# A change to a kernel

A Trainium2 kernel in Tile for eight cores. Each change is traced through the code before it is run; then its result is given, and at the end why.

## The inputs

From the reference program:

~~~python
D_MODEL = 2048
BATCH = 1
SEQ = 512
DEPTH = 1
HEAD_DIM = 128
N_HEADS = D_MODEL // HEAD_DIM
N_HEADS_A = N_HEADS // 2
N_HEADS_B = N_HEADS - N_HEADS_A
WIDTH_A = N_HEADS_A * HEAD_DIM
WIDTH_B = N_HEADS_B * HEAD_DIM
DIL_CONFIGS = ((128, 1), (512, 4), (2048, 16))
DIL_BLOCK = 128
NSA_KV_GROUPS = 2
NSA_HPG = N_HEADS_B // NSA_KV_GROUPS
KV_WIDTH_B = NSA_KV_GROUPS * HEAD_DIM
CMP_BLOCK = 32
CMP_STRIDE = 16
CMP_HIDDEN = 2 * HEAD_DIM
SEL_BLOCK = 64
SEL_TOP_N = 16
SEL_FORCED_LOCAL = 2
SEL_Q_CHUNK = 64
FORCE_BONUS = 1.0e3
WIN_SIZE = 512
WIN_BLOCK = 128
N_GATES = 3
FFN_HIDDEN = -(-(8 * D_MODEL) // (3 * 256)) * 256
RMS_EPS = 1e-6
NEG_INF = -1e30
COL_SIZES = (WIDTH_A, WIDTH_A, WIDTH_A,
             WIDTH_B,
             KV_WIDTH_B, KV_WIDTH_B,
             KV_WIDTH_B, KV_WIDTH_B,
             KV_WIDTH_B, KV_WIDTH_B,
             N_HEADS_B * N_GATES)
P_IN = sum(COL_SIZES)
kernel_name = "hybrid_dilated_nsa_swiglu_block"
def setup_float32(seed: int = 0) -> dict:
    key = jax.random.key(0)
    ks = jax.random.split(key, 20)
    f32 = jnp.float32
    nrm = lambda k, shape, fan_in: jax.random.normal(k, shape, f32) * (fan_in ** -0.5)
    gain = lambda k, shape: 1.0 + 0.02 * jax.random.normal(k, shape, f32)
    return {
        "x": jax.random.normal(ks[0], (BATCH, SEQ, D_MODEL), f32),
        "norm1_g": gain(ks[1], (DEPTH, D_MODEL)),
        "w_in": nrm(ks[2], (DEPTH, D_MODEL, P_IN), D_MODEL),
        "cmp_pe_k": 0.1 * jax.random.normal(ks[3], (DEPTH, CMP_BLOCK, HEAD_DIM), f32),
        "cmp_w1_k": nrm(ks[4], (DEPTH, CMP_BLOCK * HEAD_DIM, CMP_HIDDEN), CMP_BLOCK * HEAD_DIM),
        "cmp_w2_k": nrm(ks[5], (DEPTH, CMP_HIDDEN, HEAD_DIM), CMP_HIDDEN),
        "cmp_pe_v": 0.1 * jax.random.normal(ks[6], (DEPTH, CMP_BLOCK, HEAD_DIM), f32),
        "cmp_w1_v": nrm(ks[7], (DEPTH, CMP_BLOCK * HEAD_DIM, CMP_HIDDEN), CMP_BLOCK * HEAD_DIM),
        "cmp_w2_v": nrm(ks[8], (DEPTH, CMP_HIDDEN, HEAD_DIM), CMP_HIDDEN),
        "grp_norm_a": gain(ks[9], (DEPTH, WIDTH_A)),
        "grp_norm_b": gain(ks[10], (DEPTH, WIDTH_B)),
        "w_out": nrm(ks[11], (DEPTH, WIDTH_A + WIDTH_B, D_MODEL), WIDTH_A + WIDTH_B),
        "norm2_g": gain(ks[12], (DEPTH, D_MODEL)),
        "w_gate": nrm(ks[13], (DEPTH, D_MODEL, FFN_HIDDEN), D_MODEL),
        "w_up": nrm(ks[14], (DEPTH, D_MODEL, FFN_HIDDEN), D_MODEL),
        "w_down": nrm(ks[15], (DEPTH, FFN_HIDDEN, D_MODEL), FFN_HIDDEN),
        "final_g": gain(ks[16], (D_MODEL,)),
    }
def setup_float32(seed=0):
    import zlib
    import numpy as np
    out = dict(_drawn_inputs(seed))
    spreads = {}
    factors = {'norm1_g': 2.71,
     'cmp_pe_k': 8.0,
     'grp_norm_a': 15.389,
     'grp_norm_b': 15.802,
     'norm2_g': 5.2,
     'final_g': 8.433,
     'cmp_pe_v': 3.109}
    for name, (base, spread) in spreads.items():
        noise = np.random.default_rng([zlib.crc32(name.encode()), seed]).standard_normal(out[name].shape)
        drawn = base * np.exp(spread * noise) if base else spread * noise
        out[name] = __import__('jax').numpy.asarray(drawn.astype(out[name].dtype))
    for name, factor in factors.items():
        out[name] = (out[name] * factor).astype(out[name].dtype)
    return out
def setup_inputs():
    return {k: jnp.asarray(v).astype(jnp.bfloat16) for k, v in setup_float32(0).items()}
~~~

## The kernel

This version passes the check below.

~~~python
import numpy as np
import concourse.bass as bass
from concourse import mybir
from concourse.libnrt import (
    PhysicalAddress,
    get_dma_mask_from_physical,
    logical_to_physical_core_id,
)
BF = mybir.dt.bfloat16
F32 = mybir.dt.float32
ACTF = mybir.ActivationFunctionType
ALU = mybir.AluOpType
AX = mybir.AxisListType
S, D, HD = 512, 2048, 128
FF = 5632
FC = FF // 8
NODE = 128
NEG = -1e30
EPS = 1e-6
SCALE = 1.0 / float(np.sqrt(128.0))
C8 = ("core_a", "core_b", "hbm")
def input_shard_spec():
    return {
        "w_gate": (None, None, C8),
        "w_up": (None, None, C8),
        "w_down": (None, C8, None),
        "w_out": (None, None, C8),
        "norm2_g": (None, C8),
        "grp_norm_a": (None, C8),
        "grp_norm_b": (None, C8),
    }
def _tables():
    i = np.arange(1, 17, dtype=np.float64)
    slopes = np.exp2(-8.0 * i / 16).astype(np.float32).astype(np.float64)
    sa, sb = slopes[0::2], slopes[1::2]
    p = np.arange(128)[:, None]
    j = np.arange(512)[None, :]
    d = p + 384 - j
    mult = ((d >= 0) & (d <= 128)).astype(int) + ((d >= 0) & (d % 4 == 0)) + ((d >= 0) & (d % 16 == 0))
    lnm = np.where(mult > 0, np.log(np.maximum(mult, 1)), 0.0)
    t = np.arange(512).reshape(4, 128).T[:, :, None]
    c = np.arange(31)[None, None, :]
    rel = t - (16 * c + 31)
    out = np.zeros((8, 128, 1024 + 124), np.float32)
    for r in range(8):
        out[r, :, 0:512] = np.where(mult > 0, -sa[r] * d + lnm, NEG)
        out[r, :, 512:1024] = np.where(d >= 0, -sb[r] * d, NEG)
        out[r, :, 1024:] = np.where(rel >= 0, -sb[r] * rel, NEG).reshape(128, 124)
    return out
def _plan(node_parity, dests, count):
    phys_of = [logical_to_physical_core_id(lg, node_parity, trn_type="TRN2") for lg in range(NODE)]
    progs = {}
    for lg, ps in enumerate(phys_of):
        taken, writes = 0, []
        for rank in dests(lg % 8):
            pd = phys_of[lg - lg % 8 + rank]
            free = get_dma_mask_from_physical(ps, pd) & ~taken
            mine = [e for e in range(16) if free >> e & 1][:count]
            assert len(mine) == count
            eng = sum(1 << e for e in mine)
            taken |= eng
            writes.append((pd, eng))
        progs[ps] = (lg % 8, writes)
    return progs
def _group(rank):
    return [rank - rank % 4 + i for i in range(4)]
def _send(tc, cc, sem, dests, count, pieces_of_rank):
    plans = {}
    for arm in tc.SwitchCoreId([mybir.EngineType.Pool], n=4 * NODE):
        par = arm.node_id_4 & 1
        if par not in plans:
            plans[par] = _plan(par, dests, count)
        rank, writes = plans[par][arm.pa.phys]
        trs = []
        for pd, eng in writes:
            pa = PhysicalAddress.from_phys(pd)
            pieces = [
                ([src], [bass.Dst(dst, rid=pa.rid, pnc=pa.pnc, write_sem=sem.sem)])
                for src, dst in pieces_of_rank(rank)
            ]
            trs.append(bass.RemoteDMATransfer(dma_engine_mask=eng, pieces=pieces))
        cc.remote_dma_fused(trs)
def _group_send(tc, cc, sem, pieces_of_rank):
    _send(tc, cc, sem, _group, 4, pieces_of_rank)
def _pair_send(tc, cc, sem, flip, pieces_of_rank):
    _send(tc, cc, sem, lambda rank: [rank ^ flip], 8, pieces_of_rank)
def kernel(tc, ins, outs):
    nc = tc.nc
    out = outs[0]
    pid = nc.partition_id()
    r4 = pid % 4
    G8 = [list(range(8))]
    v, s, g, te = nc.vector, nc.scalar, nc.gpsimd, nc.tensor
    tabs_d = nc.inline_tensor(_tables(), "biastabs")
    ident_d = nc.inline_tensor(np.eye(128, dtype=np.float32), "ident32")
    bo = (np.kron(np.eye(16), np.ones((8, 8))) / D).astype(np.float32)
    sel8_d = nc.inline_tensor(np.tile(np.eye(8, dtype=np.float32), (1, 16)), "sel8")
    blk_d = nc.inline_tensor(bo, "blockones")
    with (
        tc.sbuf_pool(name="cst", bufs=1) as cst,
        tc.sbuf_pool(name="ovl", bufs=1) as ovl,
        tc.sbuf_pool(name="wk", bufs=3) as wk,
        tc.sbuf_pool(name="wp", bufs=8) as wp,
        tc.sbuf_pool(name="wn", bufs=5) as wn,
        tc.psum_pool(name="pmm", bufs=2) as pmm,
        tc.psum_pool(name="psc", bufs=2) as psc,
        tc.psum_pool(name="ptp", bufs=2) as ptp,
        tc.psum_pool(name="pac", bufs=2) as pac,
    ):
        T = lambda name, shape, dt=BF: cst.tile(shape, dt, name=name)
        O = lambda name, shape, off, dt=BF: ovl.tile(shape, dt, name=name, offset=off)
        xt = [O(f"xt{i}", [128, 1024], 40960 + 2048 * i) for i in range(4)]
        ident = T("ident", [128, 128], F32)
        identb = T("identb", [128, 128])
        ones32 = T("ones32", [128, 128], F32)
        vec1, vecs = T("vec1", [8, 128]), T("vecs", [128, 128])
        wkv, wqb, wka, wqa, wva = [O(nm, [128, 8, 256], 4096 * i) for i, nm in enumerate(("wkv", "wqb", "wka", "wqa", "wva"))]
        wvs = O("wvs", [128, 8, 134], 20480)
        tabs = T("tabs", [128, 1148], F32)
        w1k, w1v = O("w1k", [128, 8, 256], 57344), O("w1v", [128, 8, 256], 61440)
        w2k, w2v = T("w2k", [128, 2, 128]), T("w2v", [128, 2, 128])
        wo = T("wo", [128, 16, 256])
        wga = [O("wga0", [128, 4, 768], 40960)] + [T(f"wga{i}", [128, 4, 768]) for i in range(1, 4)]
        wgb = [O("wgb0", [128, 4, 640], 47104)] + [T(f"wgb{i}", [128, 4, 640]) for i in (1, 2)] + [O("wgb3", [128, 4, 640], 71680)]
        wdn = O("wdn", [128, 6, D], 0)
        xown = T("xown", [128, 4, 256])
        gf = O("gf", [128, 256], 64768)
        gf8 = O("gf8", [8, 256], 63488)
        sel8 = O("sel8", [8, 128], 64000, F32)
        sel8b = O("sel8b", [8, 128], 64512)
        blk = T("blk", [128, 128], F32)
        x2 = ins["x"][0]
        w_in = ins["w_in"][0].rearrange("(k p) c -> p k c", p=128)
        sy = nc.sync
        flow = []
        def ld(dst, src, depth=4):
            inst = sy.dma_start(out=dst, in_=src)
            if len(flow) >= depth:
                tc.add_manual_dep(
                    inst.ins,
                    flow[-depth].ins.name,
                    mybir.DependencyInfo(mybir.DependencyClass.Sync, mybir.DependencyReason.DATA),
                    reason="bounded prefetch queue",
                )
            flow.append(inst)
        hi3 = (r4 + 1) // 4
        m1, m4 = pid % 2, pid // 4
        bsel = (m1 + m4) % 2
        r2 = r4 // 2
        pr = pid // 2
        def wcol(dst, off, n, step=8):
            for k in range(0, 8, step):
                ld(dst[:, k : k + step, :], w_in[:, bass.ds(bsel * 8 + k, step), bass.ds(off, n)])
        def ldx(i):
            ld(xt[i][:], x2[128 * i : 128 * i + 128, bass.ds(bsel * 1024, 1024)])
        ldx(0)
        s.dma_start(out=ident[:], in_=ident_d[:, :])
        g.memset(vecs[:], 0.0)
        ld(vec1[:], ins["norm1_g"][0].rearrange("(k p) -> k p", p=128)[bass.ds(bsel * 8, 8), :])
        for i in range(1, 4):
            ldx(i)
        s.dma_start(out=vecs[0:2, :], in_=ins["norm2_g"][0].rearrange("(k p) -> k p", p=128))
        s.dma_start(out=vecs[2:3, :], in_=ins["grp_norm_a"][0:1, :])
        s.dma_start(out=vecs[3:4, :], in_=ins["grp_norm_b"][0:1, :])
        s.dma_start(out=vecs[32:64, :], in_=ins["cmp_pe_k"][0])
        s.dma_start(out=vecs[64:96, :], in_=ins["cmp_pe_v"][0])
        wcol(wkv, r4 * 256 + hi3 * 256 + 4096, 256, 4)
        wcol(wqb, pr * 256 + 3072, 256, 4)
        wcol(wvs[:, :, 0:128], r2 * 512 + m4 * 128 + 4864, 128)
        wcol(wvs[:, :, 128:134], pr * 6 + 5632, 6)
        wcol(wka, pr * 256 + 1024, 256, 4)
        ld(tabs[:, 512:1148], tabs_d[bass.ds(pid, 1), :, 512:1148].squeeze(0))
        wcol(wqa, pr * 256, 256, 4)
        wcol(wva, pr * 256 + 2048, 256, 4)
        for w1, nm in ((w1k, "cmp_w1_k"), (w1v, "cmp_w1_v")):
            w1d = ins[nm][0].rearrange("(l p) c -> p l c", p=128)
            for l in (0, 4):
                ld(w1[:, l : l + 4, :], w1d[:, bass.ds(r4 * 8 + l, 4), :], 3)
        ld(tabs[:, 0:512], tabs_d[bass.ds(pid, 1), :, 0:512].squeeze(0), 3)
        for w2, nm in ((w2k, "cmp_w2_k"), (w2v, "cmp_w2_v")):
            ld(w2[:], ins[nm][0].rearrange("(j p) c -> p j c", p=128), 3)
        wov = ins["w_out"][0].rearrange("(k p) c -> p k c", p=128)
        for k in (8, 12, 0, 4):
            ld(wo[:, k : k + 4, :], wov[:, k : k + 4, :], 3)
        ld(xown[:], x2.rearrange("(i p) c -> p i c", p=128)[:, :, bass.ds(pid * 256, 256)], 3)
        ld(blk[:], blk_d[:, :])
        gfv = ins["final_g"].rearrange("(f n) -> f n", f=8)
        ld(gf8[:], gfv)
        ld(sel8[:], sel8_d[:, :])
        def late_loads():
            wgv = ins["w_gate"][0].rearrange("(k p) c -> p k c", p=128)
            wuv = ins["w_up"][0].rearrange("(k p) c -> p k c", p=128)
            for k in range(0, 16, 2):
                w, m = wga[k // 4], k % 4
                ld(w[:, m : m + 2, 0:384], wgv[:, k : k + 2, 0:384], 3)
                ld(w[:, m : m + 2, 384:768], wuv[:, k : k + 2, 0:384], 3)
            for q in range(4):
                ks = slice(4 * q, 4 * q + 4)
                ld(wgb[q][:, :, 0:320], wgv[:, ks, 384:704], 2)
                ld(wgb[q][:, :, 320:384], wuv[:, ks, 640:704], 2)
                ld(wgb[q][:, :, 384:640], wuv[:, ks, 384:640], 2)
            wdv = ins["w_down"][0]
            for j in range(5):
                for c in range(0, D, 1024):
                    ld(wdn[:, j, c : c + 1024], wdv[128 * j : 128 * j + 128, c : c + 1024], 2)
            ld(wdn[0:64, 5, :], wdv[640:704, :], 2)
        v.tensor_copy(identb[:], ident[:])
        v.memset(ones32[:], 1.0)
        mhalf = T("mhalf", [128, 8], F32)
        v.memset(mhalf[:], -0.5)
        onesb = T("onesb", [128, 4])
        v.memset(onesb[:], 0.0)
        v.memset(onesb[:, 0:1], 1.0)
        v.memset(onesb[:, 3:4], 1.0)
        sel16 = T("sel16", [16, 2])
        v.tensor_copy(sel16[:, :], ident[0:16, 0:16].rearrange("p (r a) -> p a r", a=2)[:, :, 0])
        for r in range(1, 8):
            v.tensor_tensor(sel16[:], sel16[:], ident[0:16, 2 * r : 2 * r + 2], op=ALU.add)
        vps = ptp.tile([128, 1024], BF, tag="tp")
        te.transpose(vps[:, 0:8], vec1[:], identb[0:8, 0:8])
        g1c = T("g1c", [128, 8], F32)
        v.tensor_copy(g1c[:], vps[:, 0:8])
        vc = T("vc", [128, 128], F32)
        kT = [T(f"kT{t}", [128, 528]) for t in range(4)]
        vS, vW = T("vS", [128, 4, 128]), T("vW", [128, 4, 128])
        hpr = T("hpr", [128, 4, 124], F32)
        oall = [[T(f"oall{h}{a}", [128, 8, 256]) for a in range(2)] for h in range(2)]
        ssall = [T(f"ssall{h}", [16, 256]) for h in range(2)]
        hall = [T(f"hall{h}", [128, 16, 256]) for h in range(2)]
        s2all = [T(f"s2all{h}", [128, 8, 2], F32) for h in range(2)]
        hxr = [T(f"hxr{h}", [128, 2, 256]) for h in range(2)]
        prec = [oall[h][a] for h in range(2) for a in range(2)]
        fall = [hall[i // 2][:, 8 * (i % 2) : 8 * (i % 2) + 8, :] for i in range(4)]
        R = lambda name, shape, off, dt=BF: O(name, shape, 32768 + off, dt)
        rkv, rqb, rka, rqa = [R(nm, [128, 512], o) for nm, o in (("rkv", 0), ("rqb", 1024), ("rka", 3072), ("rqa", 4096))]
        rvs, rva = R("rvs", [128, 268], 2048), R("rva", [128, 4, 128], 5120)
        rssq = R("rssq", [128, 4], 2688, F32)
        pkv, pqb = O("pkv", [128, 2, 512], 49152), O("pqb", [128, 2, 512], 53760)
        pka, pqa = O("pka", [128, 2, 512], 71680), O("pqa", [128, 2, 512], 73728)
        pva = R("pva", [128, 2, 4, 128], 6144)
        pvs = O("pvs", [128, 2, 4, 67], 55808)
        pairs = [rkv, rqb, rka, rqa, rvs, rva, rssq]
        shared = pairs + kT + [vS, vW, hpr] + oall[0] + oall[1] + ssall + hall + s2all + hxr
        with tc.collective(replica_groups=G8, shared_outs=[b[:] for b in shared], sems=32) as cc:
            sems = list(cc.sems)
            def take():
                return sems.pop(0)
            def bcast(dst, src, **kw):
                sem = take()
                n = cc.remote_dma_broadcast_einops(dst, src, remote_sem=sem, **kw)
                cc.wait_inc(sem, n, acquire=[dst])
            def rsqrt_cols(dst, src, mul, n):
                tmp = wk.tile([128, 8], F32, tag="rsq")
                if mul is None:
                    v.tensor_scalar(tmp[:, 0:n], src, EPS, None, op0=ALU.add)
                else:
                    v.tensor_scalar(tmp[:, 0:n], src, mul, EPS, op0=ALU.mult, op1=ALU.add)
                g.tensor_tensor(dst, tmp[:, 0:n], mhalf[:, 0:n], op=ALU.pow)
            def bcast_cols(dst, cols, n):
                ps = ptp.tile([128, 512], F32, tag="tp")
                for i in range(n):
                    dg = wn.tile([128, 128], F32, tag="dg32")
                    v.tensor_scalar(dg[:], ident[:], cols[:, i : i + 1], None, op0=ALU.mult)
                    te.matmul(ps[:, 128 * i : 128 * i + 128], ones32[:], dg[:], start=True, stop=True)
                v.tensor_copy(dst, ps[:, 0 : 128 * n])
            xT = O("xT", [128, 8, S], 24576)
            ssq = T("ssq", [128, 4], F32)
            rstd = T("rstd", [128, 4], F32)
            rbc = T("rbc", [128, S], F32)
            junk = O("junk", [128, 1024], 65536)
            junk2 = T("junk2", [128, 256])
            kvT = O("kvT", [128, S], 52224)
            kaT, qaT, qbT = T("kaT", [128, S]), T("qaT", [128, S]), T("qbT", [128, S])
            vA = T("vA", [128, 4, 128])
            vsw = O("vsw", [128, 4, 64], 53248)
            gates = T("gates", [128, 4, 3], F32)
            def in_norm(h):
                for i in (2 * h, 2 * h + 1):
                    s.activation(junk[:], xt[i][:], ACTF.Square, accum_out=ssq[:, i : i + 1])
                    ps = ptp.tile([128, 8, 128], BF, tag="tp")
                    for k in range(8):
                        te.transpose(ps[:, k, :], xt[i][:, 128 * k : 128 * k + 128], identb[:])
                    v.tensor_tensor(
                        xT[:, :, 128 * i : 128 * i + 128], ps[:], g1c[:].unsqueeze(2).to_broadcast([128, 8, 128]), op=ALU.mult
                    )
            def pair(flip, pieces, acq):
                sem = take()
                _pair_send(tc, cc, sem, flip, pieces)
                cc.wait_inc(sem, 8, acquire=acq, expected_ns=2500)
            def send_ssq():
                pair(1, lambda rank: [(ssq[:], rssq[:])], [rssq[:]])
            def in_rsq():
                st = wk.tile([128, 4], F32, tag="ro")
                v.tensor_tensor(st[:], ssq[:], rssq[:], op=ALU.add)
                rsqrt_cols(rstd[:], st[:], 1.0 / D, 4)
            def in_bc():
                bcast_cols(rbc[:], rstd[:], 4)
            def part_mm(w, h, ms=(0, 1), ps=None):
                if ps is None:
                    ps = pmm.tile([128, 512], F32, tag="mm")
                for m in ms:
                    for k in range(8):
                        te.matmul(
                            ps[:, 256 * m : 256 * m + 256], w[:, k, 128 * m : 128 * m + 128], xT[:, k, 256 * h : 256 * h + 256],
                            start=k == 0, stop=k == 7,
                        )
                return ps[:].rearrange("p (m t) -> p m t", m=2) if 1 in ms else ps
            def part_copy(ps, part, h):
                s.copy(part[:, :, 256 * h : 256 * h + 256], ps)
            def part_scale(ps, part, h, scl=1.0):
                hs = slice(256 * h, 256 * h + 256)
                v.scalar_tensor_tensor(
                    part[:, :, hs], ps, scl, rbc[:, hs].unsqueeze(1).to_broadcast([128, 2, 256]), op0=ALU.mult, op1=ALU.mult
                )
            def own(part, m, lo, n):
                return part[:].rearrange("p m t -> p (m t)")[:, bass.ds(m * 512 + lo, n)]
            def send_kvp():
                pair(4, lambda rank: [(pkv[:, 1 - rank // 4, :], rkv[:])], [rkv[:]])
            def kv_sum():
                ps = psc.tile([128, 512], F32, tag="sc")
                v.tensor_tensor(ps[:], own(pkv, m4, 0, 512), rkv[:], op=ALU.add)
                v.tensor_tensor(kvT[:], ps[:], rbc[:], op=ALU.mult)
            def send_qb():
                pair(1, lambda rank: [(pqb[:, 1 - rank % 2, :], rqb[:])], [rqb[:]])
            def qb_sum():
                v.tensor_tensor(qbT[:], own(pqb, m1, 0, 512), rqb[:], op=ALU.add)
            def send_a(h):
                hs, hi = slice(256 * h, 256 * h + 256), slice(2 * h, 2 * h + 2)
                def pieces(rank):
                    m = 1 - rank % 2
                    return [
                        (pka[:, m, hs], rka[:, hs]),
                        (pqa[:, m, hs], rqa[:, hs]),
                        (pva[:, m, hi, :].rearrange("p i d -> p (i d)"), rva[:, hi, :].rearrange("p i d -> p (i d)")),
                    ]
                pair(1, pieces, [rka[:, hs], rqa[:, hs], rva[:, hi, :]])
            def a_sum(h):
                hs, hi = slice(256 * h, 256 * h + 256), slice(2 * h, 2 * h + 2)
                v.tensor_tensor(kaT[:, hs], own(pka, m1, 256 * h, 256), rka[:, hs], op=ALU.add)
                v.tensor_tensor(qaT[:, hs], own(pqa, m1, 256 * h, 256), rqa[:, hs], op=ALU.add)
            def va_sum(h):
                hi = slice(2 * h, 2 * h + 2)
                pv = pva[:].rearrange("p m i d -> p (m i d)")[:, bass.ds(m1 * 512 + 256 * h, 256)]
                v.tensor_tensor(
                    vA[:, hi, :].rearrange("p i d -> p (i d)"), pv, rva[:, hi, :].rearrange("p i d -> p (i d)"), op=ALU.add
                )
            def tok(h):
                ps = pmm.tile([128, 512], F32, tag="mm")
                for ii in range(2):
                    i = 2 * h + ii
                    for k in range(8):
                        te.matmul(ps[:, 134 * ii : 134 * ii + 134], xT[:, k, 128 * i : 128 * i + 128], wvs[:, k, :], start=k == 0, stop=k == 7)
                for ii in range(2):
                    i = 2 * h + ii
                    o = 134 * ii
                    s.copy(pvs[:, :, i, 0:64], ps[:, o : o + 128].rearrange("p (m c) -> p m c", m=2))
                    s.copy(pvs[:, :, i, 64:67], ps[:, o + 128 : o + 134].rearrange("p (m c) -> p m c", m=2))
            def send_vsp():
                pair(1, lambda rank: [(pvs[:, 1 - rank % 2, :, :].rearrange("p i c -> p (i c)"), rvs[:])], [rvs[:]])
            def vs_sum():
                st = wk.tile([128, 4, 67], F32, tag="vst")
                flat = st[:].rearrange("p i c -> p (i c)")
                v.tensor_tensor(flat, pvs[:].rearrange("p m i c -> p (m i c)")[:, bass.ds(m1 * 268, 268)], rvs[:], op=ALU.add)
                v.tensor_tensor(st[:], st[:], rstd[:].unsqueeze(2).to_broadcast([128, 4, 67]), op=ALU.mult)
                v.tensor_copy(vsw[:], st[:, :, 0:64])
                gt = wk.tile([128, 4, 3], F32, tag="gt")
                s.activation(gt[:], st[:, :, 64:67], ACTF.Tanh, scale=0.5)
                v.tensor_scalar(gates[:], gt[:], 0.5, 0.5, op0=ALU.mult, op1=ALU.add)
            def va(h):
                ps = pmm.tile([128, 512], F32, tag="mm")
                for ii in range(2):
                    i = 2 * h + ii
                    for k in range(8):
                        te.matmul(
                            ps[:, 256 * ii : 256 * ii + 256], xT[:, k, 128 * i : 128 * i + 128], wva[:, k, :], start=k == 0, stop=k == 7
                        )
                for ii in range(2):
                    i = 2 * h + ii
                    s.activation(
                        pva[:, :, i, :], ps[:, 256 * ii : 256 * ii + 256].rearrange("p (m d) -> p m d", m=2),
                        ACTF.Copy, scale=rstd[:, i : i + 1],
                    )
            def vec_cols():
                vps2 = ptp.tile([128, 1024], BF, tag="tp")
                te.transpose(vps2[:, 0:128], vecs[:], identb[:])
                v.tensor_copy(vc[:], vps2[:, 0:128])
            def send_kv():
                sem = take()
                _group_send(tc, cc, sem, lambda rank: [(kvT[:], kT[rank % 4][:, 0:S])])
                cc.wait_inc(sem, 16, acquire=[t[:, 0:S] for t in kT], expected_ns=2500)
            def send_vs():
                sem = take()
                def pieces(rank):
                    r = rank % 4
                    dst, c = (vS, vW)[r // 2], 64 * (r % 2)
                    return [(vsw[:, i, :], dst[:, i, c : c + 64]) for i in range(4)]
                _group_send(tc, cc, sem, pieces)
                cc.wait_inc(sem, 16, acquire=[vS[:], vW[:]], expected_ns=2500)
            kcmp = T("kcmp", [128, 31])
            vcmp = T("vcmp", [31, 128])
            hh = T("hh", [128, 2, 2, 31])
            kp = T("kp", [128, 2, 8, 31])
            def compress_pe():
                for t in range(2):
                    src = kT[t][:, bass.ds(r4 * 8, 496)].rearrange("p (c l) -> p l c", l=16)[:, 0:8, :]
                    pe = vc[:, bass.ds(r4 * 8 + 32 + 32 * t, 8)].unsqueeze(2).to_broadcast([128, 8, 31])
                    v.tensor_tensor(kp[:, t, :, :], src, pe, op=ALU.add)
            def compress1():
                ps = pac.tile([128, 512], F32, tag="acc")
                for t, w1 in enumerate((w1k, w1v)):
                    for j in range(2):
                        o = (2 * t + j) * 31
                        for l in range(8):
                            te.matmul(ps[:, o : o + 31], w1[:, l, 128 * j : 128 * j + 128], kp[:, t, l, :], start=l == 0, stop=l == 7)
                return ps
            def compress_send(ps):
                hs = O("hs", [128, 124], 70656, F32)
                v.tensor_copy(hs[:], ps[:, 0:124])
                sem = take()
                _group_send(tc, cc, sem, lambda rank: [(hs[:], hpr[:, rank % 4, :])])
                cc.wait_inc(sem, 16, acquire=[hpr[:]], expected_ns=2500)
            def compress2():
                hx = O("hx", [128, 124], 70144, F32)
                v.tensor_reduce(hx[:], hpr[:].rearrange("p r f -> p f r"), axis=AX.X, op=ALU.add)
                th = O("th", [128, 124], 71168, F32)
                s.activation(th[:], hx[:], ACTF.Tanh, scale=0.5)
                return hx, th
            def compress3(hx, th):
                v.tensor_scalar(th[:], th[:], 0.5, 0.5, op0=ALU.mult, op1=ALU.add)
                v.tensor_tensor(hh[:].rearrange("p t j c -> p (t j c)"), hx[:], th[:], op=ALU.mult)
                ps = pac.tile([128, 512], F32, tag="acc")
                for j in range(2):
                    te.matmul(ps[:, 0:31], w2k[:, j, :], hh[:, 0, j, :], start=j == 0, stop=j == 1)
                for j in range(2):
                    te.matmul(ps[0:31, 128:256], hh[:, 1, j, :], w2v[:, j, :], start=j == 0, stop=j == 1)
                s.copy(kcmp[:], ps[:, 0:31])
                s.copy(vcmp[:], ps[0:31, 128:256])
            def score_of(kind, i):
                qs = slice(128 * i, 128 * i + 128)
                if kind == "C":
                    return 31, qbT[:, qs], kcmp[:], tabs[:, 1024 + 31 * i : 1055 + 31 * i], gates[:, i, 0:1]
                n = 128 * (i + 1)
                qT, kk, t0, gate = {
                    "A": (qaT, kaT, 0, None),
                    "S": (qbT, kT[2], 512, gates[:, i, 1:2]),
                    "W": (qbT, kT[3], 512, gates[:, i, 2:3]),
                }[kind]
                t0 += 384 - 128 * i
                return n, qT[:, qs], kk[:, 0:n], tabs[:, t0 : t0 + n], gate
            def Sc(items):
                sps = psc.tile([128, 512], F32, tag="sc")
                rs = wk.tile([128, 4], F32, tag="rs", name="rs", bufs=8)
                o, todo, sts = 0, [], []
                for kind, i in items:
                    n, q, k, tab, gate = score_of(kind, i)
                    te.matmul(sps[:, o : o + n], q, k, start=True, stop=True)
                    todo.append((kind, i, n, sps[:, o : o + n], tab, gate))
                    o += n
                for x, (kind, i, n, sp, tab, gate) in enumerate(todo):
                    sb = wk.tile([128, n], F32, tag="sb", name="sb") if n > 31 else wn.tile([128, n], F32, tag="sbs", name="sbs")
                    nm = wn.tile([128, 1], F32, tag="nm")
                    v.tensor_tensor_reduce(sb[:], sp, tab, -1.0, 1e20 if kind == "C" else 3e38, ALU.add, ALU.min, nm[:])
                    pb = wn.tile([128, n], BF, tag="pb", name="pb", bufs=7) if n > 31 else wn.tile([128, n], BF, tag="pbs", name="pbs")
                    s.activation(pb[:], sb[:], ACTF.Exp, bias=nm[:], scale=-1.0, accum_out=rs[:, x : x + 1])
                    sts.append([kind, i, n, pb, gate])
                return [rs, sts]
            def Dg(grp):
                rs, sts = grp
                m = len(sts)
                if sts[0][0] == "C":
                    v.tensor_scalar(rs[:, 0:m], rs[:, 0:m], 1e-30, None, op0=ALU.max)
                ri = wk.tile([128, 4], F32, tag="ri", name="ri", bufs=8)
                v.reciprocal(ri[:, 0:m], rs[:, 0:m])
                for x, st in enumerate(sts):
                    dg = wp.tile([128, 128], BF, tag="dgb")
                    if st[4] is None:
                        v.tensor_scalar(dg[:], identb[:], ri[:, x : x + 1], None, op0=ALU.mult)
                    else:
                        v.tensor_scalar(dg[:], identb[:], ri[:, x : x + 1], st[4], op0=ALU.mult, op1=ALU.mult)
                    st.append(dg)
            def P(grp):
                pt = ptp.tile([128, 512], F32, tag="tp")
                ptb = wp.tile([128, 512], BF, tag="ptb")
                o = 0
                rows = 128
                for st in grp[1]:
                    kind, i, n, pb, gate, dg = st
                    if kind == "C":
                        rows, n = 31, 128
                        te.matmul(pt[0:31, o : o + 128], pb[:], dg[:], start=True, stop=True)
                    else:
                        for kb in range(i + 1):
                            te.matmul(
                                pt[:, o + 128 * kb : o + 128 * kb + 128], pb[:, 128 * kb : 128 * kb + 128], dg[:], start=True, stop=True
                            )
                    st.append(ptb[0:rows, o : o + n])
                    o += n
                return ptb[0:rows, 0:o], pt[0:rows, 0:o]
            def Pa(grp):
                d, x = P(grp)
                s.copy(d, x)
            def Pv(grp):
                d, x = P(grp)
                v.tensor_copy(d, x)
            def V(sts, defer=False):
                ops = pac.tile([128, 512], F32, tag="acc")
                o = ops[:, 0:128]
                mm = []
                for kind, i, n, pb, gate, dg, ptb in sts:
                    if kind == "C":
                        mm.append((vcmp[:], ptb))
                    else:
                        vt = {"A": vA, "S": vS, "W": vW}[kind]
                        for kb in range(i + 1):
                            mm.append((vt[:, kb, :], ptb[:, 128 * kb : 128 * kb + 128]))
                for j, (l, r) in enumerate(mm):
                    te.matmul(o, l, r, start=j == 0, stop=j == len(mm) - 1)
                kind, i = sts[0][0:2]
                h, a = i // 2, 0 if kind == "A" else 1
                cs = slice(128 * (i % 2), 128 * (i % 2) + 128)
                def evac():
                    s.activation(osq[h][a][:, cs], o, ACTF.Square)
                    v.tensor_scalar(osend[h][a][:, cs], o, vc[:, 2 + a : 3 + a], None, op0=ALU.mult)
                if defer:
                    return evac
                evac()
            hres = [O(f"hres{h}", [128, 2, 256], 65536, F32) for h in range(2)]
            osend = [[O(f"osend{h}{a}", [128, 256], 52224 + 1024 * h + 512 * a) for a in range(2)] for h in range(2)]
            sssend = [T(f"sssend{h}", [2, 256]) for h in range(2)]
            hsend = [O(f"hsend{h}", [128, 2, 256], 54272 + 1024 * h) for h in range(2)]
            s2send = [T(f"s2send{h}", [128, 2], F32) for h in range(2)]
            osq = [[O(f"osq{h}{a}", [128, 256], 56320 + 512 * a) for a in range(2)] for h in range(2)]
            def send_o(h, a):
                bcast(oall[h][a][:], osend[h][a][:], repeat="R p f -> S p R f")
            def send_ss(h):
                ps = pac.tile([128, 512], F32, tag="acc")
                for a in range(2):
                    te.matmul(ps[0:2, 0:256], onesb[:, 2 * a : 2 * a + 2], osq[h][a][:], start=a == 0, stop=a == 1)
                s.copy(sssend[h][:], ps[0:2, 0:256])
                bcast(ssall[h][:], sssend[h][:], repeat="R a f -> S (R a) f")
            def out_rsq(h):
                pss = psc.tile([128, 512], F32, tag="sc")
                for ii in range(2):
                    cs = slice(128 * ii, 128 * ii + 128)
                    te.matmul(pss[:, 2 * ii : 2 * ii + 2], ssall[h][:, cs], sel16[:], start=True, stop=True)
                ro = wk.tile([128, 4], F32, tag="ro")
                rsqrt_cols(ro[:], pss[:, 0:4], 1.0 / 1024, 4)
                return ro
            def out_mm(h, a):
                ps = pmm.tile([128, 512], F32, tag="mm")
                for ii in range(2):
                    cs = slice(128 * ii, 128 * ii + 128)
                    po = ps[:, 256 * ii : 256 * ii + 256]
                    for r in range(8):
                        te.matmul(po, oall[h][a][:, r, cs], wo[:, 8 * a + r, :], start=r == 0, stop=r == 7)
                return ps
            def out_b(h, a, ps, ro):
                for ii in range(2):
                    i = 2 * h + ii
                    v.scalar_tensor_tensor(
                        hres[h][:, ii, :], ps[:, 256 * ii : 256 * ii + 256], ro[:, 2 * ii + a : 2 * ii + a + 1], xown[:, i, :],
                        op0=ALU.mult, op1=ALU.add,
                    )
            def out_a(h, a, ps, ro):
                hb = O(f"hb{h}", [128, 2, 256], 67584 + 1024 * h)
                for ii in range(2):
                    v.scalar_tensor_tensor(
                        hb[:, ii, :], ps[:, 256 * ii : 256 * ii + 256], ro[:, 2 * ii + a : 2 * ii + a + 1], hres[h][:, ii, :],
                        op0=ALU.mult, op1=ALU.add,
                    )
                return hb
            def out_send(h, hb):
                pt = ptp.tile([128, 2, 2, 128], BF, tag="tp")
                for ii in range(2):
                    for j in range(2):
                        te.transpose(pt[:, j, ii, :], hb[:, ii, 128 * j : 128 * j + 128], identb[:])
                for j in range(2):
                    v.tensor_scalar(hsend[h][:, j, :], pt[:, j, :, :].rearrange("p a b -> p (a b)"), vc[:, j : j + 1], None, op0=ALU.mult)
                bcast(hall[h][:].rearrange("p (r a) f -> p r a f", a=2), hsend[h][:], repeat="R p a f -> S p R a f")
                for ii in range(2):
                    s.activation(junk2[:], hb[:, ii, :], ACTF.Square, accum_out=s2send[h][:, ii : ii + 1])
                bcast(s2all[h][:], s2send[h][:], repeat="R p a -> S p R a")
                bcast(hxr[h][:], hb[:], rearrange="R (S p) i n -> S (p R) i n", sizes={"S": 8, "p": 16})
            actT = O("actT", [128, 6, S], 57344)
            rbt = [None, None]
            def ffn_norm(h):
                s2 = wk.tile([128, 2], F32, tag="s2")
                v.tensor_reduce(s2[:], s2all[h][:].rearrange("p r a -> p a r"), axis=AX.X, op=ALU.add)
                r2 = wk.tile([128, 2], F32, tag="r2")
                rsqrt_cols(r2[:], s2[:], 1.0 / D, 2)
                return r2
            def ffn_bc(h, r2):
                rbt[h] = O(f"rb{h}", [128, 256], 69632 + 1024 * h, F32)
                bcast_cols(rbt[h][:], r2, 2)
            def ffn_half(h):
                hs = slice(256 * h, 256 * h + 256)
                def proj(w4, c0):
                    ps = pmm.tile([128, 512], F32, tag="mm")
                    for k in range(16):
                        te.matmul(ps[:, 0:256], w4[k // 4][:, k % 4, c0 : c0 + 128], hall[h][:, k, :], start=k == 0, stop=k == 15)
                    return ps
                def gate_of(pg, n):
                    gg = wk.tile([128, 256], F32, tag="sb", name="gg")
                    v.tensor_tensor(gg[0:n, :], pg[0:n, 0:256], rbt[h][0:n, :], op=ALU.mult)
                    sg = wk.tile([128, 256], F32, tag="pb", name="sg")
                    s.activation(sg[0:n, :], gg[0:n, :], ACTF.Tanh, scale=0.5)
                    v.scalar_tensor_tensor(gg[0:n, :], sg[0:n, :], 1.0, gg[0:n, :], op0=ALU.add, op1=ALU.mult)
                    return gg
                def act_of(gg, pu, j, n):
                    uu = wp.tile([128, 256], F32, tag="ptb", name="uu")
                    v.scalar_tensor_tensor(uu[0:n, :], pu, 0.5, rbt[h][0:n, :], op0=ALU.mult, op1=ALU.mult)
                    v.tensor_tensor(actT[0:n, j, hs], gg[0:n, :], uu[0:n, :], op=ALU.mult)
                def tile_j(j, r2=None):
                    if j == 5:
                        pg = proj(wgb, 256)
                        gg = gate_of(pg, 64)
                        act_of(gg, pg[64:128, 0:256], 5, 64)
                        return
                    w4, g0, u0 = (wga, 128 * j, 384 + 128 * j) if j < 3 else (wgb, 128 * j - 384, 128 * j)
                    pg = proj(w4, g0)
                    if r2 is not None:
                        ffn_bc(h, r2)
                    gg = gate_of(pg, 128)
                    pu = proj(w4, u0)
                    act_of(gg, pu[:, 0:256], j, 128)
                return tile_j
            def down_cols(i, cs):
                if 0 in cs:
                    pbs[i] = O(f"pbuf{i}", [128, D], 24576 + 4096 * i)
                pb = pbs[i]
                for c in cs:
                    ps = pmm.tile([128, 512], F32, tag="mm")
                    for k in range(6):
                        kk = 128 if k < 5 else 64
                        te.matmul(
                            ps[:], actT[0:kk, k, 128 * i : 128 * i + 128], wdn[0:kk, k, 512 * c : 512 * c + 512],
                            start=k == 0, stop=k == 5,
                        )
                    if c % 2:
                        s.copy(pb[:, 512 * c : 512 * c + 512], ps[:])
                    else:
                        v.tensor_copy(pb[:, 512 * c : 512 * c + 512], ps[:])
            def down_send(i):
                pb = pbs[i]
                bcast(prec[i][:], pb[:], rearrange="R (S p) (f n) -> S (p f) R n", sizes={"S": 8, "p": 16, "f": 8})
            def fin_sum(i):
                ps = psc.tile([128, 512], F32, tag="sc")
                te.matmul(ps[:, 0:256], identb[:], hxr[i // 2][:, i % 2, :], start=True, stop=False)
                for r in range(8):
                    te.matmul(ps[:, 0:256], identb[:], prec[i][:, r, :], start=False, stop=r == 7)
                sq = wk.tile([128, 1], F32, tag="sq")
                s.activation(junk2[:], ps[:, 0:256], ACTF.Square, accum_out=sq[:])
                return ps, sq
            def fin_rms(ps, sq):
                p1 = pac.tile([128, 512], F32, tag="acc")
                te.matmul(p1[:, 0:1], blk[:], sq[:], start=True, stop=True)
                rf = wk.tile([128, 1], F32, tag="rf")
                rsqrt_cols(rf[:], p1[:, 0:1], None, 1)
                return ps, rf
            def fin_out(i, ps, rf):
                fs = O(f"fs{i}", [128, 256], 52224 + 512 * i)
                v.scalar_tensor_tensor(fs[:], ps[:, 0:256], rf[:], gf[:], op0=ALU.mult, op1=ALU.mult)
                bcast(fall[i], fs[:], repeat="R p n -> S p R n")
                ov = out[0, 128 * i : 128 * i + 128, :].rearrange("(r t) (f n) -> t f r n", t=16, f=8)
                sy.dma_start(out=ov, in_=fall[i])
            pbs = {}
            def final_gain():
                gps = ptp.tile([128, 512], F32, tag="tp")
                te.matmul(gps[:, 0:256], sel8b[:], gf8[:], start=True, stop=True)
                v.tensor_copy(gf[:], gps[:, 0:256])
            ET = mybir.EngineType
            with tc.manual_schedule(engines={ET.PE, ET.DVE, ET.Activation, ET.Pool}):
                warm = wk.tile([128, 4], F32, tag="ro")
                s.activation(warm[:], mhalf[:, 0:4], ACTF.Square)
                in_norm(0)
                in_norm(1)
                send_ssq()
                kv0 = part_mm(wkv, 0)
                part_copy(kv0, pkv, 0)
                kv1 = part_mm(wkv, 1)
                part_copy(kv1, pkv, 1)
                in_rsq()
                send_kvp()
                in_bc()
                qb0 = part_mm(wqb, 0)
                part_scale(qb0, pqb, 0, SCALE)
                kv_sum()
                qb1 = part_mm(wqb, 1)
                part_scale(qb1, pqb, 1, SCALE)
                send_kv()
                send_qb()
                vec_cols()
                ka0 = part_mm(wka, 0)
                part_scale(ka0, pka, 0)
                qa0 = part_mm(wqa, 0)
                part_scale(qa0, pqa, 0, SCALE)
                qb_sum()
                compress_pe()
                b0 = Sc([("S", 0), ("W", 0)])
                b1 = Sc([("S", 1), ("W", 1)])
                cps = compress1()
                compress_send(cps)
                va(0)
                send_a(0)
                tok(0)
                hx, th = compress2()
                tok(1)
                send_vsp()
                compress3(hx, th)
                ka1 = part_mm(wka, 1, (0,))
                cc_ = Sc([("C", i) for i in range(4)])
                a_sum(0)
                va_sum(0)
                a01 = Sc([("A", 0), ("A", 1)])
                ka1 = part_mm(wka, 1, (1,), ka1)
                vs_sum()
                send_vs()
                Dg(a01)
                Pa(a01)
                Dg(b0)
                Dg(b1)
                a0, a1 = [[x] for x in a01[1]]
                V(a0)
                V(a1)
                send_o(0, 0)
                Pa(b0)
                Pa(b1)
                Dg(cc_)
                qa1 = part_mm(wqa, 1)
                Pa(cc_)
                cm = cc_[1]
                V(b0[1] + [cm[0]])
                V(b1[1] + [cm[1]])
                send_o(0, 1)
                send_ss(0)
                part_scale(ka1, pka, 1)
                part_scale(qa1, pqa, 1, SCALE)
                va(1)
                send_a(1)
                s2 = Sc([("S", 2)])
                w2_ = Sc([("W", 2)])
                Dg(s2)
                Dg(w2_)
                s3 = Sc([("S", 3)])
                w3 = Sc([("W", 3)])
                psa = out_mm(0, 0)
                Pa(s2)
                Pv(w2_)
                Dg(s3)
                Dg(w3)
                v2 = V(s2[1] + w2_[1] + [cm[2]], True)
                Pa(s3)
                Pa(w3)
                ro = out_rsq(0)
                psb = out_mm(0, 1)
                v2()
                out_b(0, 0, psa, ro)
                hb = out_a(0, 1, psb, ro)
                v3 = V(s3[1] + w3[1] + [cm[3]], True)
                out_send(0, hb)
                a_sum(1)
                va_sum(1)
                v3()
                send_o(1, 1)
                late_loads()
                a2 = Sc([("A", 2)])
                a3 = Sc([("A", 3)])
                Dg(a2)
                Dg(a3)
                Pa(a2)
                Pv(a3)
                V(a2[1])
                V(a3[1])
                send_o(1, 0)
                send_ss(1)
                v.tensor_copy(sel8b[:], sel8[:])
                final_gain()
                r2a = ffn_norm(0)
                gu = ffn_half(0)
                gu(0, r2a)
                gu(1)
                ro = out_rsq(1)
                psb = out_mm(1, 1)
                psa = out_mm(1, 0)
                out_b(1, 1, psb, ro)
                hb = out_a(1, 0, psa, ro)
                gu(2)
                out_send(1, hb)
                gu(3)
                gu(4)
                r2b = ffn_norm(1)
                gu(5)
                gu = ffn_half(1)
                gu(0, r2b)
                for j in range(1, 6):
                    gu(j)
                down_cols(0, (0, 1, 2, 3))
                down_send(0)
                st = None
                for i in range(1, 4):
                    down_cols(i, (0,))
                    if st:
                        fin_out(i - 2, *st)
                    down_cols(i, (1, 2))
                    st = fin_sum(i - 1)
                    down_cols(i, (3,))
                    down_send(i)
                    st = fin_rms(*st)
                fin_out(2, *st)
                fin_out(3, *fin_rms(*fin_sum(3)))
~~~

## The check

Each version is built for the chip and then run in the instruction-level simulator with its race detector on. The run must end, and the outputs must be finite and agree with the reference within bounds. A version can fail by a data race, a semaphore race, a deadlock, NaN or inf, wrong values, a read of memory that it has not written, or a refusal by the build. The simulator fills memory that was never written with NaN and refuses most reads of bytes that still belong to an earlier tile. Tile gives a tile its slot at its first write; tiles of one tag take their slots in the order in which the code first writes them, while other ready work may be reordered; a deadlock over slots is found when the kernel is built.

## Change 1, to the kernel above

~~~diff
--- before.py
+++ after.py
@@ -152,23 +152,26 @@
             for k in range(0, 8, step):
                 ld(dst[:, k : k + step, :], w_in[:, bass.ds(bsel * 8 + k, step), bass.ds(off, n)])
         def ldx(i):
-            ld(xt[i][:], x2[128 * i : 128 * i + 128, bass.ds(bsel * 1024, 1024)])
+            flow.append((sy, s)[i % 2].dma_start(out=xt[i][:], in_=x2[128 * i : 128 * i + 128, bass.ds(bsel * 1024, 1024)]))
         ldx(0)
         s.dma_start(out=ident[:], in_=ident_d[:, :])
+        wb = O("wb", [128, 512], 57344)
+        g.memset(wb[:], 0.0)
         g.memset(vecs[:], 0.0)
-        ld(vec1[:], ins["norm1_g"][0].rearrange("(k p) -> k p", p=128)[bass.ds(bsel * 8, 8), :])
-        for i in range(1, 4):
-            ldx(i)
-        s.dma_start(out=vecs[0:2, :], in_=ins["norm2_g"][0].rearrange("(k p) -> k p", p=128))
-        s.dma_start(out=vecs[2:3, :], in_=ins["grp_norm_a"][0:1, :])
-        s.dma_start(out=vecs[3:4, :], in_=ins["grp_norm_b"][0:1, :])
-        s.dma_start(out=vecs[32:64, :], in_=ins["cmp_pe_k"][0])
-        s.dma_start(out=vecs[64:96, :], in_=ins["cmp_pe_v"][0])
+        ldx(1)
+        sy.dma_start(out=vec1[:], in_=ins["norm1_g"][0].rearrange("(k p) -> k p", p=128)[bass.ds(bsel * 8, 8), :])
+        ldx(2)
+        ldx(3)
         wcol(wkv, r4 * 256 + hi3 * 256 + 4096, 256, 4)
         wcol(wqb, pr * 256 + 3072, 256, 4)
         wcol(wvs[:, :, 0:128], r2 * 512 + m4 * 128 + 4864, 128)
         wcol(wvs[:, :, 128:134], pr * 6 + 5632, 6)
+        sy.dma_start(out=vecs[32:64, :], in_=ins["cmp_pe_k"][0])
+        sy.dma_start(out=vecs[64:96, :], in_=ins["cmp_pe_v"][0])
         wcol(wka, pr * 256 + 1024, 256, 4)
+        sy.dma_start(out=vecs[0:2, :], in_=ins["norm2_g"][0].rearrange("(k p) -> k p", p=128))
+        sy.dma_start(out=vecs[2:3, :], in_=ins["grp_norm_a"][0:1, :])
+        sy.dma_start(out=vecs[3:4, :], in_=ins["grp_norm_b"][0:1, :])
         ld(tabs[:, 512:1148], tabs_d[bass.ds(pid, 1), :, 512:1148].squeeze(0))
         wcol(wqa, pr * 256, 256, 4)
         wcol(wva, pr * 256 + 2048, 256, 4)
@@ -238,7 +241,7 @@
         pkv, pqb = O("pkv", [128, 2, 512], 49152), O("pqb", [128, 2, 512], 53760)
         pka, pqa = O("pka", [128, 2, 512], 71680), O("pqa", [128, 2, 512], 73728)
         pva = R("pva", [128, 2, 4, 128], 6144)
-        pvs = O("pvs", [128, 2, 4, 67], 55808)
+        pvs = O("pvs", [128, 2, 4, 67], 40960)
         pairs = [rkv, rqb, rka, rqa, rvs, rva, rssq]
         shared = pairs + kT + [vS, vW, hpr] + oall[0] + oall[1] + ssall + hall + s2all + hxr
         with tc.collective(replica_groups=G8, shared_outs=[b[:] for b in shared], sems=32) as cc:
@@ -274,12 +277,18 @@
             vA = T("vA", [128, 4, 128])
             vsw = O("vsw", [128, 4, 64], 53248)
             gates = T("gates", [128, 4, 3], F32)
+            def heat(n):
+                ps = psc.tile([128, 512], F32, tag="sc")
+                for _ in range(n):
+                    te.matmul(ps[:], wb[:, 0:128], wb[:], start=True, stop=True)
             def in_norm(h):
                 for i in (2 * h, 2 * h + 1):
                     s.activation(junk[:], xt[i][:], ACTF.Square, accum_out=ssq[:, i : i + 1])
                     ps = ptp.tile([128, 8, 128], BF, tag="tp")
                     for k in range(8):
                         te.transpose(ps[:, k, :], xt[i][:, 128 * k : 128 * k + 128], identb[:])
+                    if i < 3:
+                        heat(1)
                     v.tensor_tensor(
                         xT[:, :, 128 * i : 128 * i + 128], ps[:], g1c[:].unsqueeze(2).to_broadcast([128, 8, 128]), op=ALU.mult
                     )
@@ -471,9 +480,13 @@
                     v.tensor_scalar(rs[:, 0:m], rs[:, 0:m], 1e-30, None, op0=ALU.max)
                 ri = wk.tile([128, 4], F32, tag="ri", name="ri", bufs=8)
                 v.reciprocal(ri[:, 0:m], rs[:, 0:m])
+                if sts[0][0] == "C":
+                    v.tensor_tensor(ri[:, 0:m], ri[:, 0:m], gates[:, :, 0], op=ALU.mult)
                 for x, st in enumerate(sts):
                     dg = wp.tile([128, 128], BF, tag="dgb")
-                    if st[4] is None:
+                    if st[0] == "C":
+                        s.activation(dg[:], identb[:], ACTF.Copy, scale=ri[:, x : x + 1])
+                    elif st[4] is None:
                         v.tensor_scalar(dg[:], identb[:], ri[:, x : x + 1], None, op0=ALU.mult)
                     else:
                         v.tensor_scalar(dg[:], identb[:], ri[:, x : x + 1], st[4], op0=ALU.mult, op1=ALU.mult)
@@ -672,6 +685,7 @@
             with tc.manual_schedule(engines={ET.PE, ET.DVE, ET.Activation, ET.Pool}):
                 warm = wk.tile([128, 4], F32, tag="ro")
                 s.activation(warm[:], mhalf[:, 0:4], ACTF.Square)
+                heat(8)
                 in_norm(0)
                 in_norm(1)
                 send_ssq()
@@ -694,46 +708,46 @@
                 part_scale(ka0, pka, 0)
                 qa0 = part_mm(wqa, 0)
                 part_scale(qa0, pqa, 0, SCALE)
-                qb_sum()
+                va(0)
+                send_a(0)
                 compress_pe()
-                b0 = Sc([("S", 0), ("W", 0)])
-                b1 = Sc([("S", 1), ("W", 1)])
                 cps = compress1()
                 compress_send(cps)
-                va(0)
-                send_a(0)
                 tok(0)
-                hx, th = compress2()
                 tok(1)
                 send_vsp()
-                compress3(hx, th)
-                ka1 = part_mm(wka, 1, (0,))
-                cc_ = Sc([("C", i) for i in range(4)])
+                qb_sum()
+                b0 = Sc([("S", 0), ("W", 0)])
                 a_sum(0)
                 va_sum(0)
                 a01 = Sc([("A", 0), ("A", 1)])
+                b1 = Sc([("S", 1), ("W", 1)])
+                hx, th = compress2()
+                ka1 = part_mm(wka, 1, (0,))
+                Dg(a01)
+                compress3(hx, th)
+                Pa(a01)
+                cc_ = Sc([("C", i) for i in range(4)])
                 ka1 = part_mm(wka, 1, (1,), ka1)
-                vs_sum()
-                send_vs()
-                Dg(a01)
-                Pa(a01)
-                Dg(b0)
-                Dg(b1)
                 a0, a1 = [[x] for x in a01[1]]
                 V(a0)
                 V(a1)
                 send_o(0, 0)
+                vs_sum()
+                send_vs()
+                Dg(b0)
+                Dg(b1)
+                Dg(cc_)
                 Pa(b0)
                 Pa(b1)
-                Dg(cc_)
+                Pa(cc_)
+                part_scale(ka1, pka, 1)
                 qa1 = part_mm(wqa, 1)
-                Pa(cc_)
                 cm = cc_[1]
                 V(b0[1] + [cm[0]])
                 V(b1[1] + [cm[1]])
                 send_o(0, 1)
                 send_ss(0)
-                part_scale(ka1, pka, 1)
                 part_scale(qa1, pqa, 1, SCALE)
                 va(1)
                 send_a(1)
@@ -743,25 +757,25 @@
                 Dg(w2_)
                 s3 = Sc([("S", 3)])
                 w3 = Sc([("W", 3)])
+                Dg(s3)
+                Dg(w3)
                 psa = out_mm(0, 0)
                 Pa(s2)
                 Pv(w2_)
-                Dg(s3)
-                Dg(w3)
-                v2 = V(s2[1] + w2_[1] + [cm[2]], True)
                 Pa(s3)
-                Pa(w3)
+                Pv(w3)
                 ro = out_rsq(0)
                 psb = out_mm(0, 1)
-                v2()
+                v2 = V(s2[1] + w2_[1] + [cm[2]], True)
                 out_b(0, 0, psa, ro)
                 hb = out_a(0, 1, psb, ro)
                 v3 = V(s3[1] + w3[1] + [cm[3]], True)
                 out_send(0, hb)
+                v2()
+                v3()
+                send_o(1, 1)
                 a_sum(1)
                 va_sum(1)
-                v3()
-                send_o(1, 1)
                 late_loads()
                 a2 = Sc([("A", 2)])
                 a3 = Sc([("A", 3)])
~~~

### Trace

1. The diff, in its order.
 - `ldx` alternates sy/s queues and appends to `flow` directly, with no bounded wait.
 - New `wb` (ovl 57344, 1024 bytes), memset on Pool. `vec1` and the `vecs` loads go to sy outside `flow`.
 - `pvs` moves from 55808 to 40960 (1072 bytes).
 - New `heat`: tag "sc", matmuls on `wb`. Called in `in_norm` for i<3, and `heat(8)` first.
 - `Dg` for "C": `ri` times `gates[:, :, 0]` on DVE, the diagonal on ACT.
 - First schedule part reordered: `va(0)`, `send_a(0)` and the A scores earlier, `vs_sum`/`send_vs` after `send_o(0, 0)`.
 - Second part: Dg(s3)/Dg(w3) earlier, `Pv(w3)`, and v2()/v3() after `out_send(0, hb)`.

2. `ldx`: i=0,2 on sy and i=1,3 on s. `flow` holds four entries before the first `wcol`, so its first load waits on `flow[-4]` = xt0 and the second on xt1 (ACT queue). Could the cross-queue order be lost? The manual dep is `DependencyClass.Sync`, and each xt tile's reader gets its own dependency. The Trainium skill's DMA page allows plain copies from either SP or ACT, ordered only by completion waits. Nothing relies on queue order here.

3. `vecs`: `g.memset(vecs[:], 0.0)` precedes five partial DMAs in code, and all write the same tile, so they are tracked write after write. Reader `vec_cols` transposes all 128 rows; rows no DMA names hold the memset zero. Could a sy load ahead of them wait on work after `vec_cols`? Ahead are wkv, wqb, wvs and wka, waiting only on earlier flow loads. It closes.

4. `wb` 57344–58368 lies inside `w1k` 57344–61440, and the `w1k` load stands in code before the `heat` reads. Which tile owns the bytes first? The `wb` memset on Pool stands in code before the `w1k` load, so `wb` is first. `w1k`'s first write then waits for `wb`'s release after the last heat (i=2). That heat needs wb, xt0–xt2, identb, g1c for freeing "tp" slots, and vec1. Every one is loaded without w1k. Later loads wait behind w1k through `flow`, but nothing before heat needs them. The existing `gf8` at 63488 inside `w1v` (61440–65536) has the same form: its load is coded before `compress1` reads w1v. No cycle.

5. `heat`: stationary [128,128] and moving [128,512] in bf16 give 512 fp32, one bank, legal. Tag "sc" has 2 slots: heat(8) takes slot 0, the i=0,1,2 heats take 1,0,1, then `kv_sum` takes 0. These tiles are never read, and successive writers up to kv_sum are on PE. kv_sum's DVE write waits for release of the slot's last heat. Zeros are finite.

6. `pvs` at 40960–42032 over xt0 (40960–43008). xt0's last reads are Square and the transposes in `in_norm(0)`; pvs is first written by `s.copy` in `tok(0)`, so it waits for that release. Afterwards wga0 (40960–47104) takes the bytes in `late_loads`, after `send_vsp` and `vs_sum`. What of the old place? osq00 is 56320–56832, and V(a0) now writes it before vs_sum reads pvs; the old range 55808–56880 would have overlapped, the new one does not.

7. Other overlays under the new order. osend00 (52224–52736) is written by V(a0) over kvT (52224–53248); kvT's last use is `send_kv`, long before. vsw (53248–53760) is written after osend00 but is disjoint, and osend10 takes it only in V(a2). osend11 (53760) covers pqb, whose last read is `qb_sum`. osq11 from v2() reuses osq01, read by `send_ss(0)`, earlier.

8. `Dg` for C: m=4, `gates[:, :, 0]` is [128,4] with step 3, matching ri. Is gates written first? `vs_sum()` stands before `Dg(cc_)`. Product: previously ident·ri·gate, now ident·(ri·gate). A fully masked row has rs clamped to 1e-30, so ri is 1e30, finite, and multiplied by pb = 0. ACT Copy with a [P,1] scale is the form `va` uses, and the Trainium skill's ScalarE page allows pointer scales.

9. Slot counts. dgb (8): a01 2, b0 2, b1 2, cc 4 = 10; entries 9 and 10 reuse a01's, freed by Pa(a01), which precedes on PE. s2, w2, s3, w3 reuse b0/b1's, freed by their P. pb (7): b0, a01, b1 = 6 before Pa(a01), and s2 is the seventh; w2 reuses a slot freed by an earlier P. ptb (8): a01, b0, b1, cc, s2, w2, s3, w3 = 8 exactly; a2 reuses a01's, consumed by V(a1). rs/ri 8 groups likewise, the ninth after the first has gone through Dg.

10. Tag "mm" (2): ka0, qa0, va0, tok0, tok1, ka1, qa1, va1, psa. va0 waits for ka0's part_scale on DVE, issued before anything that waits on va0. va1 waits for `part_scale(ka1, pka, 1)`, now before qa1 and after the second half `(1,)`, so ka1 is the rearranged view by then. Tag "acc" (2): cps, compress3, a0, a1, b0, b1, ss0, v2, v3. v3 needs ss0's slot, freed by `s.copy`; no allocation falls between v2's matmuls and v2().

11. In-order engines, middle stretch.
 - DVE: compress_pe, hs, qb_sum, b0, a_sum, va_sum, a01, b1, compress2, Dg(a01), compress3, C scores, evacuations, vs_sum.
 - PE: compress1, tok0, tok1, b0, a01, b1, ka1, compress3, P(a01), C.
 - ACT: va, tok, exp b0/a01/b1, tanh, kcmp copies, Pa(a01).
 Does any wait point forward? Dg(a01) needs exp a01, which is ahead of the tanh; P(a01) needs Dg(a01); C scores need kcmp, copied after compress3. All point backward. sb has 3 slots: a01's second needs only exp b0.

12. Pool sends: ssq, kvp, kv, qb, a(0), hs, vsp, o(0,0), vs, o(0,1), ss. Each source needs only earlier receives: o(0,0) needs a(0), and DVE passes compress2, which needs hs; V(b0) needs vs. Every core draws semaphores in the same `take()` order. send_a(1) uses the other half of pka/rka, after a_sum(0).

13. Second part. Dg(s3)/Dg(w3) need exps that ACT issues before Pa(s2). `Pv(w3)` is a DVE read of PSUM into SBUF, legal. P(s3) waits for Pa(s2)'s copy. v2()/v3() precede `send_o(1, 1)` and `send_ss(1)`.

14. Weighing: no fault followed through. The riskiest new access is the heat read of `wb` under `w1k`, closed by the first-write order and release of step 4; next is pvs over xt0, closed by in_norm preceding tok. A remaining doubt is the builder's handling of the register offset on the ACT queue, which no printed line contradicts. The forecast is a pass.

Verdict before the run: it passes the check (chance of passing: 84 in 100).

### Result

The version passed the check.

## Why change 1 passed

A near version deadlocked:

~~~text
concourse.bass_interp.DeadlockException: Deadlock detected!
Tile osq00_292 (needed by I-4305, InstActivation from kernel.py::535) is waiting for a slot of tag 'offset=56320 bytes=512 bufs=1 align_bytes=32' of pool 'ovl' (bufs=1); live tiles on the bytes of that tag's free slots: pvs_259.
Tile wgb3_156 (needed by I-5639, InstDMACopy from kernel.py::137) is waiting for a slot of tag 'offset=71680 bytes=5120 bufs=1 align_bytes=32' of pool 'ovl' (bufs=1); live tiles on the bytes of that tag's free slots: pka_256, pqa_257.
If tiles on the same bytes must be live at the same time, give one of them other bytes, for example with offset= or a larger ring window.
[cut]
~~~

From that version to this one:

~~~diff
--- before.py
+++ after.py
@@ -242,5 +242,5 @@
         pka, pqa = O("pka", [128, 2, 512], 71680), O("pqa", [128, 2, 512], 73728)
         pva = R("pva", [128, 2, 4, 128], 6144)
-        pvs = O("pvs", [128, 2, 4, 67], 55808)
+        pvs = O("pvs", [128, 2, 4, 67], 40960)
         pairs = [rkv, rqb, rka, rqa, rvs, rva, rssq]
         shared = pairs + kT + [vS, vW, hpr] + oall[0] + oall[1] + ssall + hall + s2all + hxr
~~~

The easiest break was `pvs`, read later than before. In the earlier kernel `vs_sum()` stood before `V(a0)`; now `V(a0)`, `V(a1)` and `send_o(0, 0)` stand before it. The first write of `osq00` is the Square in `V(a0)`, on bytes 56320–56832.

At the old offset 55808, `pvs` has 2·4·67·2 = 1072 bytes and ends at 56880, so it covers `osq00`. It stays live until `vs_sum` has read it.

The near version differs only in that offset. Its message says `osq00` needs a slot while `pvs` is live on those bytes. The Square coded ahead of `vs_sum` thus waits for a tile that `vs_sum` must still read. How manual scheduling closes that cycle is not printed. The `wgb3` line, held by `pka` and `pqa`, is likely a consequence: `a_sum(1)`, the last code that reads them, was not reached.

`pvs = O("pvs", [128, 2, 4, 67], 40960)` removes it. Bytes 40960–42032 belonged to `xt0`, last read in `in_norm(0)`. Their next owner is `wga0`, loaded by `late_loads()` after `vs_sum`; `pva` ends at exactly 40960. The deciding rule, that a first write waits for the bytes' live tile, is in the message.

On a chip. No chip run of this version is shown, and a pass in the simulator leaves that open.

The trace in hindsight. The forecast was right. Step 6 decided it: it gives the old range 55808–56880, the overlap with `osq00` and the new order, as the near run later showed.

Step 10 is false in "no allocation falls between v2's matmuls and v2()": `v3 = V(s3[1] + w3[1] + [cm[3]], True)` stands between them and takes one "acc" tile. The step's own count makes it harmless: of the two slots, `v3` takes the one `send_ss(0)` used, not v2's.

The pass settles step 14's doubt about the register offset on the ACT queue and step 4's `wb` under `w1k`, for the build and simulator only.

To carry over. When a reorder moves the last read of a tile at a fixed offset past another tile's first write, compare their byte ranges, including tiles whose order used to keep them apart.
